# A change to a kernel

A Trainium2 kernel in raw Bass. Each change is traced through the code before it is run; then its result is given, and at the end why.

## The inputs

From the reference program:

~~~python
D_MODEL = 1024
BATCH = 1
SEQ = 512
DEPTH = 1
ROPE_THETA = 500000.0
EPS = 1e-6
Q_BLOCK = 128
NEG = -1e30
MLA_HEADS = 8
MLA_NOPE = 64
MLA_ROPE = 32
MLA_QK = MLA_NOPE + MLA_ROPE
MLA_V = 64
MLA_Q_LORA = 768
MLA_KV_LORA = 256
NSA_HEADS = 8
NSA_KV_GROUPS = 2
NSA_REP = NSA_HEADS // NSA_KV_GROUPS
NSA_HEAD = 64
NSA_ROT = NSA_HEAD // 4
CMP_LEN = 32
CMP_STRIDE = 16
CMP_HIDDEN = 256
SEL_LEN = 64
SEL_TOP = 8
SEL_Q_BLOCK = 64
WINDOW = 256
N_NSA_BRANCH = 3
FORCE_BONUS = 1e4
KV_W = NSA_KV_GROUPS * NSA_HEAD
N_BRANCH = 2
D_FF = -(-8 * D_MODEL // (3 * 256)) * 256
N_MOD = 6
IN_SIZES = (MLA_Q_LORA, MLA_KV_LORA, MLA_ROPE, NSA_HEADS * NSA_HEAD,
            KV_W, KV_W, KV_W, KV_W, KV_W, KV_W,
            NSA_HEADS * N_NSA_BRANCH, D_MODEL, D_MODEL)
D_IN = sum(IN_SIZES)
DEPTH_2 = 2
HEAD_DIM = 64
N_HEADS = D_MODEL // HEAD_DIM
N_HEADS_A = N_HEADS // 4
N_HEADS_B = N_HEADS // 4
N_HEADS_C = N_HEADS - N_HEADS_A - N_HEADS_B
WIDTH_A = N_HEADS_A * HEAD_DIM
def setup_inputs(seed=0):
    out = dict(first_inputs(seed))
    for name, value in second_inputs(seed + 1).items():
        if name != "x":
            out[name + "_2"] = value
    return out
def setup_inputs(seed=0):
    import zlib
    import numpy as np
    out = dict(_drawn_inputs(seed))
    spreads = {}
    factors = {'norm1_gain': 8.0,
     'mla_q_a_gain': 8.0,
     'mla_kv_a_gain': 8.0,
     'mla_q_gain': 8.0,
     'mla_k_gain': 8.0,
     'nsa_q_gain': 8.0,
     'nsa_kc_gain': 8.0,
     'nsa_ks_gain': 8.0,
     'nsa_kw_gain': 8.0,
     'cmp_pos_k': 8.0,
     'cmp_w1_k': 3.048,
     'cmp_w2_k': 3.172,
     'cmp_pos_v': 4.097,
     'norm2_gain': 7.092,
     'g_mix_2': 2.992,
     'lambda_k1_2': 4.108,
     'lambda_q2_2': 2.84,
     'g_diff_2': 42.848,
     'g_ffn_2': 7.945,
     'conv_b_2': 15.498,
     'g_final_2': 22.924}
    for name, (base, spread) in spreads.items():
        noise = np.random.default_rng([zlib.crc32(name.encode()), seed]).standard_normal(out[name].shape)
        drawn = base * np.exp(spread * noise) if base else spread * noise
        out[name] = __import__('jax').numpy.asarray(drawn.astype(out[name].dtype))
    for name, factor in factors.items():
        out[name] = (out[name] * factor).astype(out[name].dtype)
    return out
~~~

## The kernel

This version passes the check below. Parts that the changes do not touch are left out, as marked.

~~~python
import math
from contextlib import ExitStack
import numpy as np
import concourse.bass as bass
from concourse import mybir
D_MODEL, SEQ = 1024, 512
P = 128
KD = D_MODEL // P
TT = SEQ // P
LAYERS = 2
MLA_HEADS, MLA_NOPE, MLA_ROPE, MLA_V = 8, 64, 32, 64
MLA_QK = MLA_NOPE + MLA_ROPE
# ... lines 13 to 39 left out
OPERAND = {"M1": "A11", "M5": "S1", "M4": "A22", "M6": "S2", "M2": "A12", "M3": "S4", "M7": "S3"}
RING = 8
class Products:
    def __init__(self, n_slabs):
        self.order = []
        for n in range(n_slabs + 1):
# ... lines 46 to 49 left out
            if n < n_slabs - 1:
                self.order += [("M6", n), ("M2", n), ("M3", n), ("M7", n)]
            if n == n_slabs - 1:
                self.order += [("M6", n), ("M3", n), ("M7", n), ("M2", n)]
# ... lines 54 to 56 left out
        self.before, held = [], {}
# ... lines 58 to 60 left out
        self.after = {before: j for j, before in enumerate(self.before) if before is not None}
# ... lines 62 to 73 left out
SEVEN = ("M1", "M5", "M6", "M2", "M3", "M7", "M4")
class PairCounts:
# ... lines 76 to 94 left out
    def low(self, n, what):
# ... lines 96 to 98 left out
        return self.pool_lows + 4 * n + {"M1": 1, "M6": 2, "M2": 3, "M7": 4}[what]
# ... lines 100 to 106 left out
IN_ORDER = ("M1", "M2", "M4", "M5", "M6", "M3", "M7")
FORM = {"M4": 3, "M5": 2, "M6": 0, "M7": 1}
class InputCounts:
    def __init__(self, layer):
        self.layer = layer
# ... lines 112 to 124 left out
    def low(self, n, what):
        if what in ("M1", "M2", "M4", "M7"):
            return self.pool_lows + 4 * n + ("M1", "M2", "M4", "M7").index(what) + 1
# ... lines 128 to 134 left out
for _name, _n in (("norm1", KD), ("norm2", KD), ("q_a", Q_LORA // P), ("kv_a", KV_LORA // P),
                  ("mix", LAYERS * KD), ("ffn", LAYERS * KD), ("final", KD), ("ada_b", N_ADA),
# ... lines 137 to 156 left out
def build(nc, xT_d, slabs_d, ada_d, c_d, cols_d, rows_d, consts_d, strips_d, pos_d, cpos_d,
# ... lines 158 to 162 left out
    with ctx:
# ... lines 164 to 181 left out
        small = sb("small", [P, 64])
# ... lines 183 to 256 left out
        t3 = at("t3", 49152, [P, KD + 1, SEQ])
        f_hi = at("f_hi", 0, [P, KD, SEQ], f32r)
        f_lo = at("f_lo", 16384, [P, KD, SEQ], f32r)
# ... lines 260 to 287 left out
        ys_hi = [at(f"ys_hi{i}", 81920 + 8192 * i, [P, 4, 256], f32r) for i in range(4)]
        ys_lo = [at(f"ys_lo{i}", 86016 + 8192 * i, [P, 4, 256], f32r) for i in range(4)]
# ... lines 290 to 299 left out
        PS = ctx.enter_context(nc.psum_tensor("PS", [P, 8, 512], f32))
# ... lines 301 to 312 left out
        def col(name, i=0, n=1):
            a = COLS[name][0]
            return cols[:, a + i:a + i + n]
# ... lines 316 to 320 left out
        halves, quarters = small[:, 32:34], small[:, 34:38]
        q_gain, q_cols, group_mask = small[:, 40:41], small[:, 42:44], small[:, 44:46]
        eps_c = small[:, 0:1]
        norm1_b = small[:, 48:56]
        lam_c = small[:, 2:3]
# ... lines 326 to 338 left out
        x_ready, sq_ready, mean_ready, root_ready = sem("x_ready"), sem("sq_ready"), sem("mean_ready"), sem("root_ready")
# ... lines 340 to 386 left out
        in_formed, xt_sum, xt_pool, xt_hi = sem("in_formed"), sem("xt_sum"), sem("xt_pool"), sem("xt_hi")
# ... lines 388 to 449 left out
        def _(sp):
# ... lines 451 to 519 left out
            for k in range(0, KD, 2):
                sp.wait_ge(part_ready, first + k + 2)
                sp.dma_start(out_d[:, k:k + 2, :], t3[:, k:k + 2, :]).then_inc(stored, 16)
            sp.wait_ge(stored, 16 * KD // 2)
        @block.gpsimd
        def _(pool):
# ... lines 526 to 551 left out
            def layer_low(layer, ct):
                b11, b12, b21, b22 = (t3[:, k:k + 4, q:q + 256] for k in (0, 4) for q in (0, 256))
                x1, x2, x3, x4 = x_sums
# ... lines 555 to 566 left out
                nc.gpsimd.tensor_tensor(x3[:], b22, b12, ALU.subtract).then_inc(part_ready, 1)
# ... lines 568 to 570 left out
                for n in range(PAIRS):
                    if n == 0:
                        for what in ("M1", "M6", "M2"):
                            low(n, what).then_inc(op_pool_low, 1)
                    pool.wait_ge(hi_done, ct.whole_hi + 2 * n + 1)
                    nc.gpsimd.tensor_tensor(w_lo[:, v, 0:1024], raw[:, v, 0:1024], w_hi[:, v, 0:1024].bitcast(f32),
                                            ALU.subtract)
                    low(n, "M7").then_inc(op_pool_low, 1)
                    pool.wait_ge(w_summed, ct.sums + 4 * n + 4)
                    low(n, "M4").then_inc(slab_split, 1)
                    pool.wait_ge(op_dve_low, ct.low(n, "V"))
                    pool.drain().then_inc(slab_split, 1)
                    if n + 1 < PAIRS:
                        for what in ("M1", "M6", "M2"):
                            low(n + 1, what).then_inc(op_pool_low, 1)
                for a, b in ((0, 512), (512, 1024), (1024, 1536), (1536, 2048)):
                    pool.wait_ge(op_hi, ct.highs + 7 * PAIRS + (1 if b < 2048 else 2))
                    last = nc.gpsimd.tensor_tensor(w_lo[:, g, a:b], raw[:, g, a:b], w_hi[:, g, a:b].bitcast(f32),
                                                   ALU.subtract)
                last.then_inc(slab_split, 1)
                own.skipped += 1
                whole_low(ct.up + N_UP + 1, PIECE)
                return ct.up + N_UP + 2
            def input_low(ct):
                def low(n, what):
                    pool.wait_ge(op_hi, ct.high(n, what))
                    return nc.gpsimd.tensor_tensor(in_ring(w_lo, ct, n, what), in_operand(ct, what),
                                                   in_ring(w_hi, ct, n, what).bitcast(f32), ALU.subtract)
                x3 = in_sums[FORM["M7"]]
                pool.wait_ge(in_formed, KD * (ct.layer + 1))
                nc.gpsimd.tensor_tensor(x3[:], in_form[:, 4:8, 256:512], in_form[:, 0:4, 256:512], ALU.subtract
                                        ).then_inc(xt_pool, 1)
                def release(n):
                    pool.wait_ge(w_summed, ct.sums + 4 * n + 4)
                    pool.drain().then_inc(slab_split, 1)
                for n in range(IN_HALVED):
                    low(n, "M1").then_inc(op_pool_low, 1)
# ... lines 608 to 621 stand in the diff
                    for half in (0, 1):
                        c = slice(1024 * half, 1024 * half + 1024)
                        pool.wait_ge(op_hi, ct.highs + 7 * IN_HALVED + 2 * s + half + 1)
                        last = nc.gpsimd.tensor_tensor(w_lo[:, slot, c], raw[:, slot, c], w_hi[:, slot, c].bitcast(f32),
                                                       ALU.subtract)
                    last.then_inc(slab_split, 1)
                own.skipped += 2 * IN_HALVED + 2
                return ct.base + N_IN2
            def halved_low():
                for j, (what, n) in enumerate(PRODUCTS.order):
                    name = OPERAND[what]
                    if name in ("S1", "S4"):
                        continue
                    if name == "A22":
                        pool.wait_ge(w_summed, 4 * n + 4)
                    pool.wait_ge(op_hi, j + 1)
                    nc.gpsimd.tensor_tensor(ring_slot(w_lo, j), operand(j), ring_slot(w_hi, j).bitcast(f32), ALU.subtract
                                            ).then_inc(slab_split if name == "A22" else op_pool_low, 1)
                own.skipped += HALVED + 1
            def split_first(n):
                pool.wait_ge(slab_loaded[n], 16)
                cuts = [slice(a, a + PIECE) for a in range(0, SLAB, PIECE)]
                def low(j):
                    pool.wait_ge(piece_hi, 4 * n + j + 1)
                    nc.gpsimd.tensor_tensor(w_lo[:, n, cuts[j]], raw[:, n, cuts[j]], w_hi[:, n, cuts[j]].bitcast(f32),
                                            ALU.subtract).then_inc(piece_split, 1)
                for j in range(4):
                    nc.gpsimd.tensor_tensor(w_hi[:, n, cuts[j]], raw[:, n, cuts[j]], zero[:, 0:PIECE], ALU.add
                                            ).then_inc(piece_hi, 1)
                    if j > 0:
                        low(j - 1)
                pool.drain().then_inc(hi_done, 1)
                low(3)
                pool.drain().then_inc(slab_split, 1)
            def heads_by(x, inv):
                for t in range(TT):
                    nc.gpsimd.tensor_tensor(x[:, t], x[:, t], inv[:, MLA_HEADS * t:MLA_HEADS * t + MLA_HEADS].unsqueeze(2)
# ... lines 659 to 675 left out
            def mla_heads():
# ... lines 677 to 692 left out
                inv = stats[:, 176:208].rearrange("p (t h) -> p t h", t=TT).unsqueeze(3)
                for t in (0, 2):
                    nc.gpsimd.tensor_tensor(kv_x[:, t:t + 2, :, MLA_NOPE:MLA_QK],
                                            k_pe[:, t:t + 2].to_broadcast([P, 2, MLA_HEADS, MLA_ROPE]),
                                            inv[:, t:t + 2].to_broadcast([P, 2, MLA_HEADS, MLA_ROPE]), ALU.mult)
# ... lines 698 to 748 left out
        class Place:
            def __init__(self):
                self.meets = self.slab = self.drain = self.norms = self.bank = 0
                self.tile = self.value = self.map = self.pair = self.acopies = self.dcopies = 0
                self.turn = self.turn_a = self.turn_d = self.part = self.ffn = self.conv = 0
# ... lines 754 to 834 left out
        def key_range(job, j):
            lo = max(0, j - 2) if job["window"] else 0
            return lo, j - lo + 1
# ... lines 838 to 913 left out
        def turn_split(src, hi, lo, n, gains=None):
            return [(lambda tt, i=i: src(tt, i), hi[:, i, :], lo[:, i, :], gains[i] if gains else None)
                    for i in range(n)]
        c_splits = turn_split(lambda tt, i: z[:, 2, tt, 128 * i:128 * i + 128] if i < 4
                              else z[:, 3, tt, 128 * (i - 4):128 * (i - 4) + 128], c_hi, c_lo, 8,
                              [col("q_a", i) for i in range(6)] + [col("kv_a", i) for i in range(2)])
# ... lines 920 to 923 left out
        def _(pe):
# ... lines 925 to 930 left out
            def norm(t, residual=True, warm=16):
                ks = (3, 5, 6, 7) if residual else range(KD)
                for k in ks:
                    if residual and k < 6:
                        pe.wait_ge(pair_ready, at_.pairs + 1)
                        at_.pairs += 1
                    else:
                        pe.wait_ge(sq_ready, KD * at_.norms + k + 1)
                    last = nc.tensor.matmul(PS[:, 0, :], mean_w, t[:, k, :], start=not residual and k == 0,
                                            stop=k == ks[-1])
                last.then_inc(mean_ready, 1)
                at_.norms += 1
                for _ in range(warm):
                    nc.tensor.matmul(PS[:, 7 if residual else 3, 0:256], ident, causal[:, 0:256], start=True, stop=True)
# ... lines 945 to 955 left out
            def slab_tokens(slot, hi, lo, k0, nk, n, banks, halves, start, stop, ready=None,
# ... lines 957 to 959 left out
                for k in range(nk):
                    if ready:
                        ready(k0 + k)
                    for tt in range(TT):
# ... lines 964 to 966 left out
                        for hf in range(halves):
                            last = three(PS[:, (banks + halves * tt + hf) % 8, 0:w], hi[:, k0 + k, ts], lo[:, k0 + k, ts],
# ... lines 969 to 986 left out
            def input_halves(ct, t, inside):
# ... lines 988 to 1000 left out
                def product(n, what):
                    if what in ("M1", "M2", "M4", "M7"):
# ... lines 1003 to 1024 left out
                    if what in ("M6", "M3", "M7"):
                        pe.wait_ge(snapped, ct.snap(n, {"M6": "M1", "M3": "M5", "M7": "M6"}[what]))
                    bank, first = in_bank(n, what), what in ("M1", "M2", "M4", "M5")
                    wh, wl = in_ring(w_hi, ct, n, what), in_ring(w_lo, ct, n, what)
                    for i in (0, 1):
                        out = PS[:, bank, 256 * i:256 * i + 256]
                        for k in range(4):
                            ts = slice(128 * i, 128 * i + 128)
                            if what in FORM:
                                xh, xl = ys_hi[FORM[what]][:, k, ts], ys_lo[FORM[what]][:, k, ts]
                            else:
                                k0, q0 = {"M1": (0, 0), "M2": (4, 0), "M3": (4, 256)}[what]
                                ts = slice(q0 + 128 * i, q0 + 128 * i + 128)
                                xh, xl = f_hi[:, k0 + k, ts], f_lo[:, k0 + k, ts]
# ... lines 1039 to 1042 left out
                    last.then_inc(slab_used if what in ("M4", "M7") else op_used, 1)
                for s in (0, 1):
                    pe.wait_ge(slab_split, base + s + 1)
                    slab_tokens((base + s) % 2, f_hi, f_lo, 4 * s, 4, 512, 0, 1, s == 0, s == 1, ready,
# ... lines 1047 to 1050 left out
                for s in (0, 1):
                    pe.wait_ge(slab_split, base + N_IN2 - 1 + s)
                    slab_tokens((base + s) % 2, f_hi, f_lo, 4 * s, 4, 512, 4, 1, s == 0, s == 1, None,
# ... lines 1054 to 1077 left out
            def project(hi, lo, n, ready, bank_ready=None, after=None, by_bank=1, first=0):
                for s in range(first, n):
                    pe.wait_ge(slab_split, at_.slab + 1)
                    slab_features(at_.slab % 2, 2, 1024, lambda k: hi[:, 2 * s + k, :], lambda k: lo[:, 2 * s + k, :],
# ... lines 1082 to 1106 left out
            def moving_half(what, k):
                if what in ("M1", "M2", "M3"):
                    k0, q0 = {"M1": (0, 0), "M2": (4, 0), "M3": (4, 256)}[what]
                    return (f_hi[:, k0 + k, q0:q0 + 256], f_lo[:, k0 + k, q0:q0 + 256])
                i = {"M5": 0, "M6": 1, "M7": 2, "M4": 3}[what]
                return xs_hi[i][:, k, :], xs_lo[i][:, k, :]
            def up_halves():
                ready = part_waits()
                for half in (0, 1):
                    for u in (0, 1):
                        n = at_.slab + 2 * half + u
                        feature_slab_fill(n % 2, 2 * half + u, n, f_hi, f_lo, ready if half == u == 0 else None,
                                          plain_first)
                for j, (what, n) in enumerate(PRODUCTS.order):
# ... lines 1121 to 1127 left out
                    if n == 0 and what in ("M5", "M6", "M7", "M4"):
                        pe.wait_ge(part_low, at_.part + {"M5": 1, "M6": 3, "M7": 2, "M4": 4}[what])
# ... lines 1130 to 1144 left out
                    if what in ("M6", "M3", "M7"):
                        pe.wait_ge(snapped, 3 * n + {"M6": 1, "M3": 2, "M7": 3}[what])
# ... lines 1147 to 1157 left out
            def feature_slab_fill(slot, quarter, n, hi, lo, ready=None, first_signal=None, bank_ready=None):
                pe.wait_ge(slab_split, n + 1)
                slab_features(slot, 8, 256, lambda k: hi[:, k, :], lambda k: lo[:, k, :],
# ... lines 1161 to 1173 left out
            def early_pair(base, layer):
# ... lines 1175 to 1178 left out
                squares_mean(t3, 4)
                at_.x += KD
                feature_slab_fill((base + 1) % 2, 1, base + 1, u_hi, u_lo, None, up_first)
            def up_pairs(layer):
# ... lines 1183 to 1186 left out
                for u in (0, 1):
                    feature_slab_fill((par + u) % 2, 2 + u, base + 2 + u, f_hi, f_lo, ready if u == 0 else None,
                                      up_first)
                for u in (0, 1):
                    pe.wait_ge(prod_ready, ct.feats + 2)
                    feature_slab_fill((par + u) % 2, u, base + 4 + u, f_hi, f_lo, None, up_first)
                x_at = at_.part
                def product(n, what):
# ... lines 1195 to 1201 left out
                    if n == 0 and what in ("M5", "M6", "M7", "M4"):
                        pe.wait_ge(part_low, x_at + {"M5": 1, "M6": 2, "M7": 3, "M4": 4}[what])
# ... lines 1204 to 1212 left out
                    if what in ("M6", "M3", "M7"):
                        pe.wait_ge(snapped, ct.snaps + 3 * n + {"M6": 1, "M3": 2, "M7": 3}[what])
# ... lines 1215 to 1223 left out
                def value(n, b):
# ... lines 1225 to 1231 left out
                    for k in range(KD):
                        last = three(PS[:, b, :], wh[:, k, bs], wl[:, k, bs], f_hi[:, k, :], f_lo[:, k, :],
# ... lines 1234 to 1295 left out
            def attend(jobs, ring, s_banks=S_BANKS, banks_ready=None, also=None, fill=FILL):
# ... lines 1297 to 1309 left out
                for step in range(plan.steps):
                    if step < n:
                        m, c, j, _ = plan.scores[step]
                        lo, nb = key_range(jobs[m], j)
# ... lines 1314 to 1320 left out
                        nc.tensor.matmul(PS[:, step % s_banks, 0:128 * nb], query_tile(jobs[m]["q"][c], j),
                                         jobs[m]["k"][:, 128 * lo:128 * (lo + nb)], start=True, stop=True
# ... lines 1323 to 1325 left out
                    for v in plan.pvs.get(step - 1, ()):
                        m, j, _ = plan.values[v]
                        lo, nb = key_range(jobs[m], j)
# ... lines 1329 to 1331 left out
                        for b in range(nb):
                            last = nc.tensor.matmul(PS[:, 6 + m % O_BANKS, 64 * j:64 * j + 64],
                                                    turned_slot(ring, v, 512)[:, 128 * b:128 * b + 128],
                                                    jobs[m]["v"](lo + b), start=b == 0, stop=b == nb - 1)
                        last.then_inc(pv_done, 1)
                    for v in plan.turns.get(step, ()):
                        m, j, i = plan.values[v]
                        lo, nb = key_range(jobs[m], j)
# ... lines 1340 to 1358 left out
            norm(t1, residual=False)
# ... lines 1360 to 1549 left out
            project(m_hi, m_lo, N_WOUT, part_waits(),
                    lambda b: pe.wait_ge(bank_free, at_.free + 8 + b + 1), mean_of_first(t3), by_bank=2)
            at_.free += 16
            def mlp(t, mean=False, early=None):
                if early is None:
                    norm(t3)
# ... lines 1556 to 1562 left out
            for layer in range(LAYERS):
# ... lines 1564 to 1606 left out
                        two_transpose(turn_step[step], 3)
                    if step in o2_step:
                        o2_transpose(o2_step[step])
                attend(two_jobs, (ring_2, ring_x, ring_y), s_banks=3, banks_ready=two_operands, also=o2_also, fill=FILL_2)
                at_.turn += KD
                at_.turn_a += KD
                at_.turn_d += KD
                order = [i for _, i, _ in O2_TURNS] + [3]
                def o2_banks(b):
                    if b < 3:
                        pe.wait_ge(scores_masked, at_.tile)
                    elif b == 3:
                        pe.wait_ge(turned_dve, base + KD)
                    elif b < 6:
                        pe.wait_ge(copied_act, at_.acopies)
                        pe.wait_ge(copied_dve, at_.dcopies)
                    else:
                        pe.wait_ge(out_used, m0 + len(two_jobs))
                def last_turn(b):
                    if b == 2:
                        o2_transpose(KD - 1)
                pe.wait_ge(slab_split, at_.slab + 1)
                slab_features(at_.slab % 2, 2, 1024, lambda k: o_hi[:, k, :], lambda k: o_lo[:, k, :],
                              lambda b: b, True, False, ready=lambda k: pe.wait_ge(turned_dve, base + order.index(k) + 1),
                              bank_ready=o2_banks, order=(0, 1, 2, 4, 5, 6, 7, 3), after=last_turn)
                at_.slab += 1
                project(o_hi, o_lo, N_WOUT, lambda k: pe.wait_ge(turned_dve, base + order.index(k) + 1),
                        None, first=1)
                mlp(t4 if layer < LAYERS - 1 else t3, layer == LAYERS - 1, layer)
            norm(t3, warm=0)
            meet()
        @block.scalar
        def _(act):
            at_ = Place()
# ... lines 1641 to 1647 stand in the diff
                    A(PS[:, k, :] if residual and k in (0, 2, 4) else t[:, k, :], xT[:, k, :], ACT.Square
                      ).then_inc(sq_ready, 1)
                if residual:
                    at_.x += KD
# ... lines 1652 to 1658 stand in the diff
                for k in range(KD):
                    act.wait_ge(part_ready, at_.part + k + 1)
                    if shift is None:
                        A(hi[:, k, :], t[:, k, :], ACT.Copy).then_inc(part_hi, 1)
                    else:
                        A(hi[:, k, :], t[:, k, :], ACT.Identity, bias=shift[:, k:k + 1]).then_inc(part_hi, 1)
                at_.part += KD
            def gained(t, hi, gain):
                A(small[:, 8:9], eps_c, ACT.Sqrt)
                for k in range(KD):
                    act.wait_ge(x_ready, at_.x + k + 1)
                    A(PS[:, 5, :] if k == 5 else t[:, k, :], xT[:, k, :], ACT.Square).then_inc(sq_ready, 1)
                    A(hi[:, k, :], xT[:, k, :], ACT.Copy, scale=gain[:, k:k + 1]).then_inc(gain_hi, 1)
                for k in range(KD):
                    A(in_form[:, k, :], xT[:, k, :], ACT.Copy, scale=gain[:, k:k + 1]).then_inc(in_formed, 1)
                at_.x += KD
                at_.norms += 1
                at_.mixes += 1
            def input_halves(ct):
                layer = ct.layer
                def form_high(what, ready, n):
                    act.wait_ge(ready, n)
                    A(ys_hi[FORM[what]][:], in_sums[FORM[what]][:], ACT.Copy).then_inc(xt_hi, 1)
                def high(n, what):
                    name = OPERAND[what]
                    if name[0] == "S":
                        act.wait_ge(w_summed, ct.sums + 4 * n + {"S1": 2, "S2": 2, "S4": 3, "S3": 4}[name])
                    else:
                        m = ct.slab(n, 0 if name == "A11" else 1)
                        act.wait_ge(slab_loaded[m % 2], 16 * (m // 2) + 16)
                    A(in_ring(w_hi, ct, n, what), in_operand(ct, what), ACT.Copy).then_inc(op_hi, 1)
                def last_high(s, half):
                    m, c = ct.base + N_IN2 - 2 + s, slice(1024 * half, 1024 * half + 1024)
                    act.wait_ge(slab_loaded[m % 2], 16 * (m // 2) + 16)
# ... lines 1693 to 1704 left out
                A(tok, tok, ACT.Sqrt, bias=eps_c).then_inc(root_ready, 1)
                form_high("M6", xt_sum, 3 * layer + 3)
                form_high("M7", xt_pool, layer + 1)
# ... lines 1708 to 1714 left out
                for n in range(IN_HALVED):
# ... lines 1716 to 1723 left out
                    high(n, "M7")
# ... lines 1725 to 1754 left out
            def turn_split_high(items, bank0=0):
                for n, (_, hi, lo, gain) in enumerate(items):
                    act.wait_ge(turned, at_.turn + n + 1)
                    A(hi, PS[:, (bank0 + n) % 8, :], ACT.Copy, scale=1.0 if gain is None else gain).then_inc(turned_act, 1)
                at_.turn += len(items)
            def root(v, d):
                A(v, v, ACT.Sqrt, scale=1.0 / d, bias=eps_c[0:v.shape[0]])
            def attend(jobs, ring, also=None, late=None):
# ... lines 1763 to 1765 left out
                for step in range(plan.steps):
                    if step < n:
# ... lines 1768 to 1770 left out
                        if plan.before[step] is not None:
                            act.wait_ge(probsT_ready, v0 + plan.before[step] + 1)
                        A(probs_slot(ring, plan.slots[step], 128 * nb),
                          masked_slot(ring, plan.masks[step], 128 * nb), ACT.Exp,
                          scale=-1.0,
                          bias=negmax[:, step % 8:step % 8 + 1],
# ... lines 1777 to 1799 left out
            norm(t1, None, residual=False)
            def first_mod(k):
                act.wait_ge(mod_summed, k + 1)
                A(mod[:, KD + k:KD + k + 1], mod[:, KD + k:KD + k + 1], ACT.Identity, scale=col("norm1", k),
                  bias=norm1_b[:, k:k + 1])
                A(mod[:, k:k + 1], mod[:, k:k + 1], ACT.Identity, bias=col("ada_b", k)).then_inc(mod_ready, 1)
            for k in (0, 1, 2):
                first_mod(k)
            for k in range(KD):
# ... lines 1809 to 1812 left out
                A(h_hi[:, k, :], PS[:, 5, :], ACT.Identity, bias=mod[:, k:k + 1]).then_inc(part_hi, 1)
# ... lines 1814 to 1841 left out
            A(stats[:, 0:40], stats[:, 0:40], ACT.Sqrt, scale=1.0 / HD, bias=eps_c).then_inc(heads_root, 1)
# ... lines 1843 to 1860 left out
            A(stats[0:N_PAIR, 48:49], stats[0:N_PAIR, 48:49], ACT.Sqrt, scale=1.0 / HD, bias=eps_c[0:N_PAIR]
# ... lines 1862 to 1871 left out
            A(c_p[:, :, 0:N_PAIR], c_sm[:, :, 0:N_PAIR], ACT.Exp, scale=-1.0).then_inc(c_probs, 1)
# ... lines 1873 to 1880 left out
            A(stats[:, 136:140], stats[:, 136:140], ACT.Sqrt, scale=1.0 / KV_LORA, bias=eps_c).then_inc(latents_root, 1)
# ... lines 1882 to 1901 left out
            A(stats[:, 40:48], stats[:, 40:48], ACT.Sqrt, scale=1.0 / HD, bias=eps_c).then_inc(heads_root, 1)
# ... lines 1903 to 1929 left out
            def mla_also(step):
# ... lines 1931 to 1937 left out
                if step == 8:
                    act.wait_ge(mla_sum, 3)
                    A(stats[:, 144:208], stats[:, 144:208], ACT.Sqrt, scale=1.0 / MLA_QK, bias=eps_c
# ... lines 1941 to 1961 left out
            def early_parts(t, gain, third):
                A(small[:, 8:9], eps_c, ACT.Sqrt)
# ... lines 1964 to 1972 left out
                A(t[:, KD, :], PS[:, 4, :], ACT.Sqrt, bias=eps_c).then_inc(root_ready, 1)
                high_parts(t, f_hi)
# ... lines 1975 to 1979 left out
            def mlp_halves():
                shift = mod[:, 3 * KD:4 * KD]
                norm(t3, f_hi, shift)
                for k in range(KD):
                    act.wait_ge(part_low, at_.part - KD + k + 1)
                    A(t3[:, k, :], t3[:, k, :], ACT.Identity, bias=shift[:, k:k + 1]).then_inc(x_shifted, 1)
# ... lines 1986 to 1999 left out
                def high(j):
# ... lines 2001 to 2003 left out
                    if before is None:
# ... lines 2005 to 2067 left out
            def mlp(layer):
                ct = COUNTS[layer]
                g, v = ct.slot, 1 - ct.slot
                early_parts(t3, col("ffn", layer * KD, KD), ct.up + 2)
                def start(f):
# ... lines 2073 to 2088 left out
                    for t, src, fb in ((tg, gate, 0), (tv, val, FB)):
                        w = COLS["conv_w"][0] + (layer * 3 + 2) * 2 * FB + fb + f
                        c = COLS["conv_b"][0] + layer * 2 * FB + fb + f
                        last = A(t, src, ACT.Identity, scale=cols[:, w:w + 1], bias=cols[:, c:c + 1])
# ... lines 2093 to 2139 left out
                for n in range(PAIRS):
# ... lines 2141 to 2151 left out
                    high(n, "M7")
# ... lines 2153 to 2159 left out
                    if final:
                        act.wait_ge(slab_loaded[g], 16 * ((ct.up + N_UP) // 2) + 16)
                        act.wait_ge(op_used, ct.used(n, "M7"))
# ... lines 2163 to 2186 left out
            for layer in range(LAYERS):
                gained(t4, f_hi, col("mix", layer * KD, KD))
                input_halves(INPUTS[layer])
                act.wait_ge(lam_summed, layer + 1)
                A(small[:, 4:6], small[:, 4:6], ACT.Exp).then_inc(lam_ready, 1)
# ... lines 2192 to 2210 left out
                    A(o2_splits[i][1], PS[:, 3, :], ACT.Copy).then_inc(turned_act, 1)
                def o2_also(step):
                    if step == DIFF_SQ:
                        act.wait_ge(out_used, m0 + 8)
                        A(sq_2[:], O2[:, :, 768:1024], ACT.Square).then_inc(diff_sq, 1)
                    if step == DIFF_ROOT:
                        act.wait_ge(diff_sum, layer + 1)
                        A(stats[:, 0:16], stats[:, 0:16], ACT.Sqrt, scale=1.0 / HD, bias=eps_c).then_inc(diff_root, 1)
                def single_turns(step):
                    if step - 1 in turn_step:
                        two_taken(turn_step[step - 1])
                    if step - 1 in o2_step:
                        n = o2_step[step - 1]
                        o2_high(n, O2_TURNS[n][1])
                attend(two_jobs, (ring_2, ring_x, ring_y), also=o2_also, late=single_turns)
                o2_high(KD - 1, 3)
                at_.turn += KD
                at_.slab += N_WOUT
                mlp(layer)
            norm(t3, None)
            meet()
        @block.vector
        def _(dve):
            at_ = Place()
            meet = meeting("dve", dve, at_)
            V = nc.vector
            def then(_ins):
                dve.drain()
            def low_part(k, t, hi, lo, shift=None):
                dve.wait_ge(part_hi, at_.part + k + 1)
                if shift is None:
                    V.tensor_tensor(lo[:, k, :], t[:, k, :], hi[:, k, :].bitcast(f32), ALU.subtract
                                    ).then_inc(part_low, 1)
                else:
# ... lines 2245 to 2256 stand in the diff
                    if k < KD:
                        V.scalar_tensor_tensor(out=t[:, k, :], in0=xT[:, k, :], scalar=scale[:, k:k + 1],
                                               in1=inv, op0=ALU.mult, op1=ALU.mult
                                               ).then_inc(part_ready, 1)
                    if hi is not None and k > 0:
                        low_part(k - 1, t, hi, lo, shift)
                at_.part += KD
            def banks(use):
                for b in range(8):
                    if b < 7:
                        dve.wait_ge(bank_done, at_.bank + b + 1)
                    else:
                        dve.wait_ge(slab_used, at_.slab)
                    use(b)
                at_.bank += 7
            def residual(n, t, factor=None, gained=None, early=None, layer=None):
                at_.slab += n
                low0 = 2 * KD * at_.mixes
                def gained_low(k):
                    dve.wait_ge(gain_hi, low0 + k + 1)
                    V.scalar_tensor_tensor(out=f_lo[:, k, :], in0=xT[:, k, :], scalar=gained[:, k:k + 1],
                                           in1=f_hi[:, k, :].bitcast(f32), op0=ALU.mult, op1=ALU.subtract
                                           ).then_inc(gain_low, 1)
                def early_part(k):
                    dve.wait_ge(gain_hi, KD * (2 * layer + 1) + k + 1)
                    V.scalar_tensor_tensor(out=u_lo[:, k, :], in0=xT[:, k, :], scalar=early[:, k:k + 1],
                                           in1=u_hi[:, k, :].bitcast(f32), op0=ALU.mult, op1=ALU.subtract
                                           ).then_inc(gain_low, 1)
                folded = gained is not None or early is not None
                def fold(k, n, into=PS[:, 5, :]):
                    dve.wait_ge(sq_ready, KD * at_.norms + n)
                    last = V.tensor_tensor(into, PS[:, 5, :], t[:, k, :], ALU.add)
                    if k < 7:
                        dve.drain()
                    return last
                def use(k):
                    if factor is None:
# ... lines 2294 to 2307 left out
                    if gained is not None and k > 0:
                        gained_low(k - 1)
                    if early is not None and k > 0:
# ... lines 2311 to 2314 left out
                if early is not None:
                    early_part(KD - 1)
                if gained is not None:
# ... lines 2318 to 2323 left out
                if gained is not None:
                    b11, b12, b21, b22 = (in_form[:, k:k + 4, q:q + 256] for k in (0, 4) for q in (0, 256))
                    x2, _, x1, x4 = in_sums
                    def form_low(what):
                        V.tensor_tensor(ys_lo[FORM[what]][:], in_sums[FORM[what]][:], ys_hi[FORM[what]][:].bitcast(f32),
# ... lines 2329 to 2339 left out
                    dve.wait_ge(xt_hi, 4 * at_.mixes + 1)
# ... lines 2341 to 2344 left out
                    dve.wait_ge(root_ready, at_.roots)
                    V.reciprocal(tok, tok)
                    dve.drain().then_inc(tok_inv, 1)
                    dve.wait_ge(xt_hi, 4 * at_.mixes - 2)
# ... lines 2349 to 2356 left out
            def turn_split_low(items, bank0=0):
                for n, (_, hi, lo, gain) in enumerate(items):
                    dve.wait_ge(turned_act, at_.turn_a + n + 1)
                    V.scalar_tensor_tensor(out=lo, in0=PS[:, (bank0 + n) % 8, :], scalar=1.0 if gain is None else gain,
                                           in1=hi.bitcast(f32), op0=ALU.mult, op1=ALU.subtract
# ... lines 2362 to 2388 left out
            def scale_heads(x, inv, gain, d0=0):
                shape = list(x.shape)
                then(V.tensor_tensor(x, x, inv.rearrange("p (t h) -> p t h", t=shape[1]).unsqueeze(3)
# ... lines 2392 to 2395 left out
            def attend(jobs, ring, s_banks=S_BANKS, also=None, late=None):
# ... lines 2397 to 2399 left out
                for step in range(plan.steps):
                    if step < n:
# ... lines 2402 to 2404 left out
                        if plan.masked_before[step] is not None:
# ... lines 2406 to 2436 left out
            def join(ring, plan, jobs, tiles):
# ... lines 2438 to 2442 left out
                then(V.reciprocal(r, two))
# ... lines 2444 to 2450 left out
            def finish(jb, m, of):
                inv = stats[:, 216 + 4 * (m % 2):220 + 4 * (m % 2)]
                then(V.reciprocal(inv, rowsum[:, of, :]))
                if jb["coef"] is not None:
                    then(V.tensor_tensor(inv, inv, jb["coef"], ALU.mult))
                o = PS[:, 6 + m % O_BANKS, 0:TT * HD].rearrange("p (t d) -> p t d", t=TT)
                by = inv.unsqueeze(2).to_broadcast([P, TT, HD])
# ... lines 2458 to 2460 left out
                else:
                    for tt in range(TT):
                        V.scalar_tensor_tensor(out=jb["out"][:, tt, :], in0=o[:, tt, :], scalar=inv[:, tt:tt + 1],
                                               in1=jb["out"][:, tt, :], op0=ALU.mult, op1=ALU.add)
                    dve.drain().then_inc(out_used, 1)
            V.memset(small[:, 0:32], EPS)
# ... lines 2467 to 2498 left out
            then(V.scalar_tensor_tensor(out=norm1_b, in0=col("ada_b", KD, KD), scalar=1.0, in1=col("norm1", 0, KD),
# ... lines 2500 to 2503 left out
            dve.wait_ge(root_ready, 1)
            then(V.reciprocal(PS[:, 4, :], PS[:, 1, :]))
# ... lines 2506 to 2576 left out
            then(V.reciprocal(stats[:, 0:40], stats[:, 0:40]))
# ... lines 2578 to 2584 left out
            then(V.reciprocal(stats[0:N_PAIR, 48:49], stats[0:N_PAIR, 48:49]))
# ... lines 2586 to 2619 left out
            then(V.reciprocal(sums, sums))
# ... lines 2621 to 2626 left out
            then(V.reciprocal(stats[:, 128:140], stats[:, 128:140]))
# ... lines 2628 to 2640 left out
            then(V.reciprocal(stats[:, 40:48], stats[:, 40:48]))
# ... lines 2642 to 2662 left out
            def mla_also(step):
# ... lines 2664 to 2677 left out
                if step == 10:
                    dve.wait_ge(mla_root, 1)
                    V.reciprocal(stats[:, 144:208], stats[:, 144:208]).then_inc(mla_inv, 1)
# ... lines 2681 to 2687 left out
            scaled(t2, g_hi, g_lo, inv_rms[:], sc1, sh1)
# ... lines 2689 to 2693 left out
            then(V.tensor_tensor(mod[:, 2 * KD:5 * KD], mod[:, 2 * KD:5 * KD], col("ada_b", 2 * KD, 3 * KD), ALU.add))
            then(V.scalar_tensor_tensor(out=sc2, in0=sc2, scalar=1.0, in1=col("norm2", 0, KD), op0=ALU.add,
# ... lines 2696 to 2720 left out
            residual(N_WOUT, t3, gt1)
            def mlp_halves():
                norm(t3, f_hi, f_lo, sc2, sh2)
                dve.wait_ge(x_shifted, KD)
                b11, b12, b21, b22 = (t3[:, k:k + 4, q:q + 256] for k in (0, 4) for q in (0, 256))
                x1, x2, x3, x4 = x_sums
                V.tensor_tensor(x1[:], b12, b11, ALU.subtract).then_inc(part_ready, 1)
                then(V.tensor_tensor(x3[:], b22, b12, ALU.subtract).then_inc(part_ready, 1))
# ... lines 2729 to 2743 left out
                def sums(n):
# ... lines 2745 to 2754 left out
                    if n > 0:
                        dve.wait_ge(op_pool_low, PRODUCTS.pool_low[PRODUCTS.at["M7", n - 1]])
# ... lines 2757 to 2764 left out
                def take_22(n):
                    used("M7", n)
# ... lines 2767 to 2787 left out
                plain(0)
                plain(1)
                sums(0)
                low("M5", 0)
                plain(2)
                plain(3)
                low("M3", 0)
                for n in range(HALVED):
                    if n > 0:
                        take_22(n - 1)
                    if n + 1 < HALVED:
                        sums(n + 1)
                        low("M5", n + 1)
                    if n > 0 and n % 2 == 0:
                        multiply(n // 2 - 1)
                    if n + 1 < HALVED:
                        take_11(n)
                        low("M3", n + 1)
                        take_12(n)
                b_low(0)
                b_low(1)
                take_12(HALVED - 1)
                take_22(HALVED - 1)
                dve.wait_ge(op_hi, len(PRODUCTS.order) + 1)
                V.tensor_tensor(w_lo[:, 0, 1024:2048], raw[:, 0, 1024:2048], w_hi[:, 0, 1024:2048].bitcast(f32),
                                ALU.subtract).then_inc(op_dve_low, 1)
                take_11(HALVED - 1)
                for f in range(2, 8):
                    b_low(f)
                multiply(HALVED // 2 - 1)
                for f in range(8, FB):
                    b_low(f)
                at_.slab += N_UP
                modulate_more(3 * KD, 5, ada_last, aux[:, 0, :])
# ... lines 2822 to 2828 stand in the diff
                    gate, val, _ = gate_of(f)
                    dve.wait_ge(conv_started, ct.feats + f + 1)
                    for tap in (1, 0):
                        for t, src, fb in ((tg, gate, 0), (tv, val, FB)):
                            w = COLS["conv_w"][0] + (layer * 3 + tap) * 2 * FB + fb + f
                            sh = 2 - tap
                            V.scalar_tensor_tensor(out=t[:, sh:], in0=src[:, 0:SEQ - sh], scalar=cols[:, w:w + 1],
                                                   in1=t[:, sh:], op0=ALU.mult, op1=ALU.add)
                        last = dve.drain()
                    last.then_inc(conv_ready, 1)
                def product(f):
                    dve.wait_ge(silu_ready, ct.feats + f + 1)
                    V.tensor_tensor(a_all[:, f, :], gate_of(f)[2], tv, ALU.mult).then_inc(prod_ready, 1)
                def sums(n):
                    w = pair_blocks(ct)
                    a11, a12, a21, a22 = (w[:, k:k + 4, f:f + 128] for f in (0, 128) for k in (0, 4))
                    s1, s2, s3, s4 = (pair_sum(i, n) for i in (1, 2, 3, 4))
                    dve.wait_ge(slab_loaded[ct.slot], 16 * (ct.gate_slab(n) // 2) + 16)
                    dve.drain()
                    then(V.tensor_tensor(s1, a21, a22, ALU.add).then_inc(w_summed, 1))
                    if n > 0:
                        dve.wait_ge(op_pool_low, ct.low(n - 1, "M6"))
                    then(V.tensor_tensor(s2, s1, a11, ALU.subtract).then_inc(w_summed, 1))
                    V.tensor_tensor(s4, a12, s2, ALU.subtract).then_inc(w_summed, 1)
                    if n > 0:
                        dve.wait_ge(op_pool_low, ct.low(n - 1, "M7"))
                    V.tensor_tensor(s3, a11, a21, ALU.subtract).then_inc(w_summed, 1)
                def low(n, what):
                    dve.wait_ge(op_hi, ct.high(n, what))
                    V.tensor_tensor(pair_ring(w_lo, ct, n, what), pair_operand(ct, n, what),
                                    pair_ring(w_hi, ct, n, what).bitcast(f32), ALU.subtract).then_inc(op_dve_low, 1)
                def take(n, what, bank, half, q, signal):
                    dve.wait_ge(op_used, ct.used(n, what))
                    if what == "M3":
# ... lines 2863 to 2869 left out
                for b in (0, 1):
# ... lines 2871 to 2874 left out
                    for bank in (b, 2 + b):
                        V.tensor_tensor(PS[:, bank, :], PS[:, bank, :], t3[:, KD, :], ALU.mult)
# ... lines 2877 to 2893 left out
                for n in range(PAIRS):
# ... lines 2895 to 2904 left out
                    take(n, "M7", 4, 1, 256, c22_taken)
# ... lines 2906 to 2920 left out
                residual(N_DOWN, t4 if following < LAYERS else t3, None,
                         col("mix", following * KD, KD) if following < LAYERS else None)
            mlp_halves()
            for layer in range(LAYERS):
# ... lines 2925 to 2928 left out
                def rope(chunk):
# ... lines 2930 to 2936 left out
                    if chunk == 3:
                        for i, (a, b) in enumerate((("lq1", "lk1"), ("lq2", "lk2"))):
                            then(V.tensor_tensor_reduce(out=lam_junk[:], in0=row(a, layer * DIFF, DIFF),
                                                        in1=row(b, layer * DIFF, DIFF), scale=1.0, scalar=0.0,
                                                        op0=ALU.mult, op1=ALU.add, accum_out=small[:, 4 + i:5 + i]))
# ... lines 2942 to 2949 left out
                def last_sums(n):
# ... lines 2951 to 2954 left out
                    if n > 0:
                        dve.wait_ge(op_pool_low, ct.low(n - 1, "M7"))
# ... lines 2957 to 2972 left out
                dve.wait_ge(xt_hi, 4 * layer + 3)
                V.tensor_tensor(ys_lo[FORM["M6"]][:], in_sums[FORM["M6"]][:], ys_hi[FORM["M6"]][:].bitcast(f32),
# ... lines 2975 to 2977 left out
                for n in range(IN_HALVED):
# ... lines 2979 to 2995 left out
                    take(n, "M7", 1, 1).then_inc(c22_taken, 1)
                    take(n, "M7", 1, 0).then_inc(c21_taken, 1)
# ... lines 2998 to 3013 left out
                then(V.tensor_tensor(lam_c, small[:, 5:6], small[:, 4:5], ALU.subtract))
# ... lines 3015 to 3025 left out
                def o2_also(step):
# ... lines 3027 to 3030 left out
                    if step == DIFF_SCALE:
                        dve.wait_ge(diff_root, layer + 1)
                        then(V.reciprocal(stats[:, 0:16], stats[:, 0:16]))
# ... lines 3034 to 3047 left out
                residual(N_WOUT, t3, early=col("ffn", layer * KD, KD), layer=layer)
                mlp(layer)
            norm(t3, None, None, col("final", 0, KD))
# ... lines 3051 to 3065 left out
def host_arrays(a):
# ... lines 3067 to 3090 left out
    for layer in range(LAYERS):
# ... lines 3092 to 3095 left out
    col_src = {"norm1": a["norm1_gain"], "norm2": a["norm2_gain"], "q_a": a["mla_q_a_gain"],
               "kv_a": a["mla_kv_a_gain"], "mix": a["g_mix_2"], "ffn": a["g_ffn_2"], "final": a["g_final_2"],
# ... lines 3098 to 3136 left out
~~~

## The check

Each version is built for the chip and then run in the instruction-level simulator with its race detector on. The run must end, and the outputs must be finite and agree with the reference within bounds. A version can fail by a data race, a semaphore race, a deadlock, NaN or inf, wrong values, a read of memory that it has not written, or a refusal by the build. The simulator fills memory that was never written with NaN and refuses most reads of bytes that still belong to an earlier tile.

## Change 1, to the kernel above

~~~diff
--- before.py
+++ after.py
@@ -608,14 +608,14 @@
                     if n > 0:
                         release(n)
                     low(n, "M2").then_inc(op_pool_low, 1)
+                    if n == 0:
+                        pool.wait_ge(xt_hi, 4 * ct.layer + 4)
+                        nc.gpsimd.tensor_tensor(ys_lo[FORM["M7"]][:], x3[:], ys_hi[FORM["M7"]][:].bitcast(f32),
+                                                ALU.subtract)
                     low(n, "M4").then_inc(op_pool_low, 1)
                     if n == 0:
                         release(n)
                     release(n)
-                    if n == 0:
-                        pool.wait_ge(xt_hi, 4 * ct.layer + 4)
-                        nc.gpsimd.tensor_tensor(ys_lo[FORM["M7"]][:], x3[:], ys_hi[FORM["M7"]][:].bitcast(f32),
-                                                ALU.subtract)
                     low(n, "M7").then_inc(op_pool_low, 1)
                 for s in (0, 1):
                     slot = (ct.slot + s) % 2
@@ -1641,7 +1641,7 @@
             meet = meeting("act", act, at_)
             A = nc.scalar.activation
             def norm(t, hi, shift=None, residual=True):
-                A(small[:, 8:9], eps_c, ACT.Sqrt)
+                A(small[:, 8:9], eps_c, ACT.Ln if residual else ACT.Sqrt)
                 for k in range(KD):
                     if residual:
                         act.wait_ge(x_ready, at_.x + k + 1)
@@ -1652,7 +1652,12 @@
                 at_.norms += 1
                 act.wait_ge(mean_ready, at_.norms)
                 at_.roots += 1
-                A(t[:, KD, :] if residual else PS[:, 1, :], PS[:, 0, :], ACT.Sqrt, bias=eps_c).then_inc(root_ready, 1)
+                if residual:
+                    A(t[:, KD, :], PS[:, 0, :], ACT.Ln, bias=eps_c)
+                    act.drain()
+                    A(t[:, KD, :], t[:, KD, :], ACT.Exp, scale=-0.5).then_inc(root_ready, 1)
+                else:
+                    A(PS[:, 1, :], PS[:, 0, :], ACT.Sqrt, bias=eps_c).then_inc(root_ready, 1)
                 if hi is not None:
                     high_parts(t, hi, shift)
             def high_parts(t, hi, shift=None):
@@ -2245,12 +2250,13 @@
                     V.scalar_tensor_tensor(out=lo[:, k, :], in0=t[:, k, :], scalar=shift[:, k:k + 1],
                                            in1=hi[:, k, :].bitcast(f32), op0=ALU.add, op1=ALU.subtract
                                            ).then_inc(part_low, 1)
-            def norm(t, hi, lo, scale, shift=None, kept=None):
+            def norm(t, hi, lo, scale, shift=None, rooted=False):
                 at_.norms += 1
                 at_.roots += 1
                 dve.wait_ge(root_ready, at_.roots)
-                inv = t[:, KD, :] if kept is None else kept[:]
-                then(V.reciprocal(inv, t[:, KD, :]))
+                inv = t[:, KD, :]
+                if rooted:
+                    then(V.reciprocal(inv, inv))
                 scaled(t, hi, lo, inv, scale, shift)
             def scaled(t, hi, lo, inv, scale, shift=None):
                 for k in range(KD + 1):
@@ -2822,7 +2828,7 @@
                 then(V.tensor_tensor(gt2, gt2, col("ada_b", 5 * KD, KD), ALU.add))
                 residual(N_DOWN, t4, gt2, col("mix", 0, KD))
             def mlp(layer):
-                norm(t3, f_hi, f_lo, col("ffn", layer * KD, KD))
+                norm(t3, f_hi, f_lo, col("ffn", layer * KD, KD), rooted=True)
                 ct = COUNTS[layer]
                 v = 1 - ct.slot
                 def taps(f):
~~~

### Trace

1. The diff, hunk by hunk.
 - Pool, `input_low`: for `n == 0`, the wait `xt_hi >= 4 * ct.layer + 4` and the write of `ys_lo[FORM["M7"]]` move from after two `release` calls to before `low(0, "M4")`. `x3` and `ys_hi[1]` are read.
 - ACT `norm`: the one-column warm-up on `small[:, 8:9]` becomes Ln when `residual`.
 - ACT `norm`: the Sqrt into `t[:, KD, :]` becomes Ln, `act.drain()`, then Exp with scale -0.5, in place. Exp carries `root_ready`. The non-residual branch keeps Sqrt into `PS[:, 1, :]`.
 - DVE `norm`: `kept` goes and `rooted` comes. The reciprocal runs only if `rooted`.
 - DVE `mlp`: passes `rooted=True`.

2. Pool move, the bytes. `FORM["M7"]` is 1, so `ys_lo[1]` starts at 86016 + 8192 = 94208 and holds 4 × 256 × 4 = 4096 bytes, to 98304. `ys_hi[1]` is at 90112 to 94208. Both inputs and the output are SBUF, legal for Pool. Input `x3` is written by Pool at the head of `input_low`, with `.then_inc(xt_pool, 1)`.
 Is `x3` complete on every Q7 core when Pool reads it? ACT runs `form_high("M7", xt_pool, layer + 1)`, waits for that completion, writes `ys_hi[1]` and increments `xt_hi`. Pool waits for that fourth increment. The wait travels with the instruction, so both inputs are ordered. For layer 0 the target is 4, for layer 1 it is 8; four forms per layer match, since `FORM` has four entries and DVE waits for `4 * layer + 3` for M6, the form printed just before M7.

3. Pool move, the reader. PE's M7 reads `ys_lo[1]`. In the printed Pool order the write still precedes `low(0, "M7").then_inc(op_pool_low, 1)`. Does anything between weaken it? The new neighbours after it are the M4 low and two `release` calls, each containing `pool.drain()`. The drains now lie between the write and the M7 increment, so the increment follows an idle engine. The order to the reader is stronger than before.

4. Pool move, older users of bytes 94208 to 98304. The write loses the preceding `w_summed, ct.sums + 4` wait from the two releases. Could that wait have protected a previous reader? ACT reaches the fourth `xt_hi` only after `form_high("M6", xt_sum, 3 * layer + 3)`, which waits for DVE's sums made at the end of `residual`; DVE there has already waited for the banks and for `slab_used`. `ys_hi[1]` and the other forms in the adjoining bytes are filled under the same chain. The memory map around 81920 is only partly printed, so an alias read by DVE between the third `xt_sum` and the last `w_summed` cannot be excluded by lines, but none is printed.

5. Pool move, waits that could close a cycle. Pool now holds back `low(0, "M4")` until ACT has formed M7. ACT's chain to it: the `tok` Sqrt, `form_high("M6")`, `form_high("M7")`, all before ACT's `for n in range(IN_HALVED)`. M6 needs DVE's sum; M7 needs `xt_pool`, issued by Pool at the start. Does any of these need Pool's M4 low? That would require the token mean feeding `tok` to be issued by PE after its M4 product, or DVE's third sum to follow a take of M4. DVE makes the sums in `residual`, ahead of the loop holding `take`. The mean's place on PE is in left-out lines. DVE's reciprocal of `tok` waits on `root_ready` inside `residual`, before its loop, which fits a mean that comes early. ACT's ring highs before that point (for n = 0) have fresh slots to write or depend on M1 and M2 only as printed. No printed line makes a cycle.

6. For n = 1 and later the block is skipped, because of `if n == 0`; the Pool order is M1, release, M2, M4, release, M7, as before. Counts on `op_pool_low` and `slab_split` are unchanged in number and order for all n, since the moved instruction carries no increment.

7. ACT warm-up. `eps_c` is `small[:, 0:1]`, set by `V.memset(small[:, 0:32], EPS)`. Ln of 1e-6 is about -13.8: finite. The target `small[:, 8:9]` is the same column as before and overlaps none of the printed named columns 0, 2, 4:6, 32 and up.

8. ACT Ln and Exp. `PS[:, 0, :]` is read after `mean_ready`, as the Sqrt was. Ln(mean + eps) is written to `t[:, KD, :]`, then Exp(-0.5·that) gives (mean + eps)^-1/2. Is the in-place read on the same engine ordered? The Trainium skill's PSUM page says a drain waits for the engine to go fully idle, and `act.drain()` stands between. `root_ready` still increments once, now on Exp, so bank 0 is released later, never earlier. PE's warm matmuls write bank 7, not 0. The mean of squares is non-negative and eps is added, so Ln has a positive argument: no NaN.

9. Precision. The Trainium skill's ScalarE page reports exp off by up to 165 ULP, about 2e-5 relative, on the chip. The ln argument is moderate, so rounding in ln adds about 1e-6. An error of this size is a common factor per token and is small against the sqrt path's own table error.

10. Pairing of producers and consumers, the place where a double or missing reciprocal would give wrong values. ACT `norm(t3, f_hi, shift)` in `mlp_halves` pairs with DVE `norm(t3, f_hi, f_lo, sc2, sh2)`: inverse root made by ACT, `rooted` False. ACT `mlp(layer)` calls `early_parts`, which still writes `ACT.Sqrt` into `t[:, KD, :]`; DVE `mlp` passes `rooted=True`, so the reciprocal is kept, and the later `ALU.mult` by `t3[:, KD, :]` sees the inverse. The final ACT `norm(t3, None)` pairs with DVE `norm(t3, None, None, col("final", 0, KD))`, unrooted: right. The opening `norm(t1, None, residual=False)` keeps Sqrt, and DVE does `V.reciprocal(PS[:, 4, :], PS[:, 1, :])` itself. `t2` uses `scaled` with `inv_rms` directly. No printed call passes `kept`.

11. DVE without the reciprocal: `scaled` reads `t[:, KD, :]` on DVE right after `root_ready`, which Exp's completion raises. The removed drain guarded only the removed write.

12. Weighing. The riskiest access is Pool's earlier `ys_lo[1]` write, closed by the `xt_hi` wait and the M7 increment behind it; the remaining doubt is the unseen PE position of the token mean. The normalisation change pairs correctly at every printed call. The forecast is a pass.

Verdict before the run: it passes the check (chance of passing: 84 in 100).

### Result

The version passed the check.

## Why change 1 passed

A near version produced NaN or inf:

~~~text
NonfiniteError: dt.float32@xT_set:[[4096, 128], [1, 512]]_acted has 65536 nonfinite elements, 100%
~~~

From that version to this one:

~~~diff
--- before.py
+++ after.py
@@ -2251,9 +2251,12 @@
                                            in1=hi[:, k, :].bitcast(f32), op0=ALU.add, op1=ALU.subtract
                                            ).then_inc(part_low, 1)
-            def norm(t, hi, lo, scale, shift=None):
+            def norm(t, hi, lo, scale, shift=None, rooted=False):
                 at_.norms += 1
                 at_.roots += 1
                 dve.wait_ge(root_ready, at_.roots)
-                scaled(t, hi, lo, t[:, KD, :], scale, shift)
+                inv = t[:, KD, :]
+                if rooted:
+                    then(V.reciprocal(inv, inv))
+                scaled(t, hi, lo, inv, scale, shift)
             def scaled(t, hi, lo, inv, scale, shift=None):
                 for k in range(KD + 1):
@@ -2826,5 +2829,5 @@
                 residual(N_DOWN, t4, gt2, col("mix", 0, KD))
             def mlp(layer):
-                norm(t3, f_hi, f_lo, col("ffn", layer * KD, KD))
+                norm(t3, f_hi, f_lo, col("ffn", layer * KD, KD), rooted=True)
                 ct = COUNTS[layer]
                 v = 1 - ct.slot
~~~

The change moves the inverse root to ACT: the residual `norm` now ends in `A(t[:, KD, :], t[:, KD, :], ACT.Exp, scale=-0.5).then_inc(root_ready, 1)`, so DVE `norm` must not invert again. The easiest break is the one DVE caller whose ACT partner is not that `norm`. ACT `mlp(layer)` calls `early_parts`, which still has `A(t[:, KD, :], PS[:, 4, :], ACT.Sqrt, bias=eps_c).then_inc(root_ready, 1)`. DVE `mlp` therefore needs the reciprocal, and `norm(t3, f_hi, f_lo, col("ffn", layer * KD, KD), rooted=True)` keeps it through `if rooted: then(V.reciprocal(inv, inv))`. The rule comes from the code: each `root_ready` producer must match what its consumer multiplies by.

The near version lacked exactly these lines, so `mlp` multiplied by the root where the inverse was due, in `scaled` and also in `V.tensor_tensor(PS[:, bank, :], PS[:, bank, :], t3[:, KD, :], ALU.mult)`. Its run ended with 65536 nonfinite elements, 100%, reported under the name of a [128, 512] view in the `xT_set` buffer. The message gives that view with the suffix `_acted`, but neither the line nor the path; likely the wrongly scaled activations grew through the two layers until they overflowed.

In-place Ln then Exp is separated by `act.drain()`, which the Trainium skill's PSUM page describes as waiting for the engine to go fully idle.

The trace in hindsight. Step 10 decided it: it pairs `early_parts`' Sqrt with `rooted=True`, which the near version lacked, and with the later multiply by `t3[:, KD, :]`. Step 9 is false where it says the exp error is "small against the sqrt path's own table error": the ScalarE page gives 165 ULP measured for exp and 58 for sqrt, so it is larger; 165 ULP is still about 2e-5. Its 1e-6 for ln has no source, since the page gives no error for ln. Steps 4 and 5 rested on left-out lines, the memory map near 81920 and PE's place for the token mean; the pass settles both doubts for the simulator, not for a chip. Step 5's remark that early ring highs "have fresh slots" was a guess. The 4096-byte tile and the `xt_hi` targets 4 and 8 recount correctly.

To carry over. When a reciprocal moves from the consumer into the producer of a shared value, pair every consumer call with the instruction that raises its semaphore, including producers that bypass the edited function, and check later uses of the same buffer.
